# A change to a kernel

A Trainium2 kernel in raw Bass. Each change is traced through the code before it is run; then its result is given, and at the end why.

## The inputs

From the reference program:

~~~python
D_MODEL = 1024
BATCH = 1
SEQ = 512
DEPTH = 2
GRID_W = 64
CTX_LEN = 256
N_MIXERS = 3
DN_ALPHA = (2 * DEPTH) ** 0.25
DN_BETA = (8 * DEPTH) ** -0.25
LN_EPS = 1e-5
RK_HEAD = 64
RK_HEADS = D_MODEL // RK_HEAD
RK_DECAY_LORA = 64
RK_ICLR_LORA = 64
RK_GATE_LORA = 128
RK_DECAY_SCALE = math.exp(-0.5)
RK_GN_EPS = 64e-5
POOL_WINDOWS = (2, 4, 8, 16)
POOL_GROUP = D_MODEL // len(POOL_WINDOWS)
GDN_HEAD = 128
GDN_HEADS = D_MODEL // GDN_HEAD
GDN_CONV = 4
GDN_CHUNK = 64
GDN_NORM_EPS = 1e-6
GDN_IN = 4 * D_MODEL + 4 * GDN_HEADS
D_FF = 2816
N_EXPERTS = 8
TOP_K = 2
D_FF_EXPERT = 1408
N_RWKV_LAYERS = len(range(0, DEPTH, N_MIXERS))
N_POOL_LAYERS = len(range(1, DEPTH, N_MIXERS))
N_GDN_LAYERS = len(range(2, DEPTH, N_MIXERS))
N_DENSE_LAYERS = len(range(0, DEPTH, 2))
N_MOE_LAYERS = len(range(1, DEPTH, 2))
DEPTH_2 = 1
GLA_HEADS = 4
GLA_VAL_WIDTH = D_MODEL // 2
GLA_DV = GLA_VAL_WIDTH // GLA_HEADS
GLA_DK = GLA_DV // 2
GLA_KEY_WIDTH = GLA_HEADS * GLA_DK
def setup_inputs(seed=0):
    out = dict(first_inputs(seed))
    for name, value in second_inputs(seed + 1).items():
        if name != "x":
            out[name + "_2"] = value
    return out
def setup_inputs(seed=0):
    import zlib
    import numpy as np
    out = dict(_drawn_inputs(seed))
    spreads = {}
    factors = {'ctx': 2.813,
     'c_ctx': 2.87,
     'rk_lnx_b': 4.004,
     'moe_router_b': 3.148,
     'gla_norm_w_2': 9.849,
     'router_group_b_2': 12.626,
     'router_expert_b_2': 13.763,
     'final_norm_w_2': 8.029,
     'rk_k_k': 3.644,
     'norm2_w_2': 3.794}
    for name, (base, spread) in spreads.items():
        noise = np.random.default_rng([zlib.crc32(name.encode()), seed]).standard_normal(out[name].shape)
        drawn = base * np.exp(spread * noise) if base else spread * noise
        out[name] = jnp.asarray(drawn.astype(out[name].dtype))
    for name, factor in factors.items():
        out[name] = (out[name] * factor).astype(out[name].dtype)
    return out
~~~

## The kernel

This version passes the check below. Parts that the changes do not touch are left out, as marked.

~~~python
import math
from contextlib import ExitStack
import numpy as np
import concourse.bass as bass
from concourse import mybir
F32 = mybir.dt.float32
I32 = mybir.dt.int32
U32 = mybir.dt.uint32
ALU = mybir.AluOpType
ACT = mybir.ActivationFunctionType
AX = mybir.AxisListType
P = 128
D = 1024
KC = D // P
SEQ = 512
CTX = 256
TOK = CTX + SEQ
# ... lines 18 to 22 left out
LN_EPS = 1e-5
RMS_EPS = 1e-6
# ... lines 25 to 27 left out
RK_GN_EPS = 64e-5
CHUNK = 64
HG = 4
D_FF = 2816
# ... lines 32 to 93 left out
VECTORS = {}
def column(name, chunks):
    VECTORS[name] = (sum(n for _, n in VECTORS.values()), chunks)
# ... lines 97 to 107 left out
class Signal:
    HEAD = 128
    def __init__(self, sem, head=HEAD):
        self.sem, self.base = sem, head
    def at(self, n):
        return self.base + n
class Kit:
    pass
def build(nc, t, out):
    with ExitStack() as top:
# ... lines 118 to 120 left out
        def sb(name, shape, dt=F32, stack=top):
            return stack.enter_context(nc.sbuf_tensor(name, shape, dt))
        k.sb = sb
        sem = lambda name: Signal(top.enter_context(nc.semaphore(name)))
        dma_sem = lambda name: Signal(top.enter_context(nc.semaphore(name)), 0)
        k.ps = top.enter_context(nc.psum_tensor("ps", [P, 8, 512], F32))
        k.prod_a, k.prod_v, k.free_a, k.free_v = sem("prod_a"), sem("prod_v"), sem("free_a"), sem("free_v")
        k.a_for_t, k.v_for_t, k.a_for_v, k.v_for_a = sem("a_for_t"), sem("v_for_t"), sem("a_for_v"), sem("v_for_a")
        k.v_for_p, k.p_for_t, k.p_for_v = sem("v_for_p"), sem("p_for_t"), sem("p_for_v")
        k.used, k.normed = sem("used"), sem("normed")
        k.prep_t, k.prep_a, k.prep_v = sem("prep_t"), sem("prep_a"), sem("prep_v")
        k.passed, k.sp_passed = sem("passed"), sem("sp_passed")
        k.named = {"prod_a": k.prod_a, "prod_v": k.prod_v, "free_a": k.free_a, "free_v": k.free_v,
                   "a_for_t": k.a_for_t, "v_for_t": k.v_for_t, "p_for_t": k.p_for_t, "a_for_v": k.a_for_v,
                   "p_for_v": k.p_for_v, "v_for_a": k.v_for_a, "v_for_p": k.v_for_p, "used": k.used, "normed": k.normed,
                   "passed": k.passed, "sp_passed": k.sp_passed, "prep_t": k.prep_t, "prep_a": k.prep_a, "prep_v": k.prep_v}
        k.landed = [dma_sem(f"landed{n}") for n in range(6)]
        k.loaded = [dma_sem(f"loaded{n}") for n in range(8)]
        k.gathered = [dma_sem(f"gathered{n}") for n in range(2)]
        k.scattered, k.slots_back = dma_sem("scattered"), dma_sem("slots_back")
        k.stored = [sem(f"stored{n}") for n in range(2)]
        k.sq = sb("sq", [P, len(SQUARES), P])
        k.vec = sb("vec", [P, NVEC])
        k.mod = sb("mod", [P, 2, 6 * KC, 2])
        k.x = sb("x", [P, KC, SEQ])
        k.square = lambda name: k.sq[:, SQ[name], :]
        k.v = lambda name: k.vec[:, VECTORS[name][0]:VECTORS[name][0] + VECTORS[name][1]]
        k.eps = sb("eps", [P, 4])
        k.c2 = sb("c2", [P, KC, 2])
        k.router_w = {"moe": sb("moe_wr", [P, KC, 32]), "hier": sb("hier_wr", [P, KC, 64])}
        k.router_bias, k.iota = sb("router_bias", [P, 44]), sb("iota", [P, 40])
        k.tokid = sb("tokid", [P, NT], I32)
        k.router_in = top.enter_context(nc.semaphore("router_in"))
        def scratch(name, shape, dt=F32):
            return nc.dram_tensor(name, shape, dt, kind="Internal").ap()
        k.r_d, k.k_d, k.kk_d = (scratch(n, [P, KC, TOK]) for n in ("r_d", "k_d", "kk_d"))
# ... lines 157 to 169 stand in the diff
            wb = sb("wb_rk_w_o", [P, 2, KC, 512], stack=s)
            stage_rwkv_out(k, y, wb, t["rk_w_o"])
            stage_project_residual(k, wb, y, k.mod[:, 0, 2 * KC:3 * KC, 0])
        stage_ffn(k)
        stage_pool(k)
# ... lines 175 to 177 left out
        stage_second_moe(k)
        stage_output(k)
def own_signal(k, stack, name):
    signal = stack.enter_context(k.nc.semaphore(name))
    k.own_signals.append(signal)
# ... lines 183 to 298 stand in the diff
        xx = k.sb("xx", [P, KC, TOK], stack=s)
        mix = k.sb("mix", [P, 2, KC, TOK], stack=s)
        zero = k.sb("zero", [P, CTX], stack=s)
        slots = [wb2[:, 0, :, :], wb2[:, 1, :, :], k.x[:, :, :]]
        wl = k.sb("wl", [P, 2, KC, P], stack=s)
        vst = k.sb("rkv_out", [P, 4, D], stack=s)
        slot_stored = [own_signal(k, s, f"slot_stored{j}") for j in range(4)]
        st = vst[:, :, 0:TOK]
        RH, WH, KH, VH, AH, GH = range(6)
        order = [RH, KH, VH, WH, AH, GH]
        weight_of = {RH: 0, KH: 1, VH: 2}
        groups = {RH: KC, KH: KC, VH: TOK // P, WH: 1, AH: 1, GH: 1}
        first = {}
        for m in order:
            first[m] = sum(groups[q] for q in order[:order.index(m)])
# ... lines 314 to 320 stand in the diff
                    if n >= 3:
                        used = first[RH if n < 5 else KH] + (8 if n == 4 else 4)
                        sp.wait_ge(k.prod_a.sem, k.prod_a.at(used))
                    src = t["rk_w_rkv"][0, weight_of[m]].rearrange("(c p) n -> p c n", p=P)
                    sp.dma_start(slots[n % 3], src[:, :, n % 2 * 512:(n % 2 + 1) * 512]).then_inc(k.landed[n % 3].sem, 16)
                for n, (m, name) in enumerate(((WH, "rk_w1"), (AH, "rk_a1"), (GH, "rk_g1"))):
# ... lines 327 to 329 left out
                    if m == GH:
                        sp.dma_start(wl[:, slot, :, :], t[name][0].rearrange("(c p) n -> p c n", p=P)).then_inc(
                            k.landed[3 + n].sem, 16)
                    else:
                        for z in range(2):
                            sp.dma_start(wl[:, slot, :, z * RK_LORA:(z + 1) * RK_LORA],
                                         t[name][0, z].rearrange("(c p) n -> p c n", p=P)).then_inc(
                                k.landed[3 + n].sem, 16)
                load_routers(k, sp)
            @block.vector
            def _(dve):
# ... lines 341 to 351 left out
                def differences(c):
                    grid = lambda m: m[:, c, CTX:TOK].rearrange("p (r w) -> p r w", w=GRID_W)
                    d, g = grid(xx), grid(h)
                    W, R = GRID_W, ROWS
# ... lines 356 to 371 left out
                for c in range(-2, KC):
# ... lines 373 to 378 left out
                    ins = dve.drain()
                    if c >= 0:
                        ins.then_inc(chunk_mixed, 1)
# ... lines 382 to 384 left out
                a, b = slice(0, KC // 2), slice(KC // 2, KC)
# ... lines 386 to 388 left out
                minus(xx[:, b, CTX - 1:CTX], None, h[:, b, CTX - 1:CTX])
                dve.drain()
                for n in range(1, len(order)):
                    if n >= 2:
                        dve.wait_ge(k.prod_a.sem, k.prod_a.at(first[order[n - 1]]))
# ... lines 394 to 399 stand in the diff
                    pe.wait_ge(k.landed[half_of_r].sem, k.landed[half_of_r].at(16))
                    for c in range(KC):
                        if half_of_r == 0:
                            pe.wait_ge(chunk_mixed, c + 1)
                        for g in range(4):
                            if half_of_r and c == 0:
                                pe.wait_ge(k.free_a.sem, k.free_a.at(g + 1))
                            mm = pe.matmul(k.ps[:, 2 * g, :], slots[half_of_r][:, c, g * P:(g + 1) * P],
                                           mix[:, 0, c, CTX:TOK], start=c == 0, stop=c == KC - 1)
                            if c == KC - 1:
                                mm.then_inc(k.prod_a.sem, 1)
                for n, m in enumerate(order[1:], 1):
                    pe.wait_ge(k.v_for_t.sem, k.v_for_t.at(n))
                    x = mix[:, n % 2, :, :]
                    if m in weight_of:
                        halves = [2 * weight_of[m], 2 * weight_of[m] + 1]
                        for n in halves:
                            pe.wait_ge(k.landed[n % 3].sem, k.landed[n % 3].at(16 * (n // 3 + 1)))
                    else:
                        q = 3 + hid[m]
                        pe.wait_ge(k.landed[q].sem, k.landed[q].at(16 if m == GH else 32))
# ... lines 421 to 437 left out
            def _(act):
                act.wait_ge(k.v_for_a.sem, k.v_for_a.at(1))
                act.dma_start(k.r_d[:, :, 0:CTX], zero[:, :].unsqueeze(1).to_broadcast([P, KC, CTX])).then_inc(
                    k.loaded[1].sem, 16)
                for m in order:
                    for g in range(groups[m]):
                        number = first[m] + g
                        act.wait_ge(k.prod_a.sem, k.prod_a.at(number + 1))
                        if m == RH:
                            banks = k.ps[:, number % 4 * 2:number % 4 * 2 + 1, :]
                            slot = st[:, number % 4, 0:SEQ]
                        elif m != VH:
                            banks = k.ps[:, number % 4 * 2:number % 4 * 2 + 2, 0:half]
                            slot = st[:, number % 4, :]
                        else:
                            banks = k.ps[:, number % 4 * 2:number % 4 * 2 + 2, :]
# ... lines 454 to 457 left out
                        act.activation(slot.rearrange("p (a b) -> p a b", a=1 if m == RH else 2), banks, f,
                                       scale=0.5 if m == GH else 1.0)
                        act.drain().then_inc(k.free_a.sem, 1)
                        if m == VH:
                            dst = k.v_d[g * P:(g + 1) * P, :]
                        elif m in hid:
                            dst = k.hid_d[hid[m]]
                        elif m == RH:
                            dst = k.r_d[:, g, CTX:TOK]
                        else:
                            dst = k.k_d[:, g, :]
                        act.dma_start(dst, slot).then_inc(slot_stored[number % 4], 16)
# ... lines 470 to 472 left out
        k.prod_a.base += total
        k.free_a.base += total
        k.v_for_t.base += len(order) - 1
        k.v_for_a.base += 1
        k.loaded[1].base += 16
# ... lines 478 to 484 stand in the diff
    with ExitStack() as s:
        kk = k.sb("kk", [P, KC, TOK], stack=s)
        sqr = k.sb("kk_sq", [P, 2, TOK], stack=s)
        norm = k.sb("kk_norm", [H, 2, half], stack=s)
        rows = k.sb("kk_rows", [H, D], stack=s)
        halves = lambda m: m.rearrange("p (a b) -> p a b", a=2)
        with nc.Block() as block:
            @block.sync
            def _(sp):
                for n in range(2):
                    sp.dma_start(kk[:, n * 4:n * 4 + 4, :], k.k_d[:, n * 4:n * 4 + 4, :]).then_inc(k.loaded[n].sem, 16)
                sp.dma_start(rows[:, :], t["head_rows"]).then_inc(k.loaded[2].sem, 16)
                for n in range(2):
                    sp.wait_ge(k.v_for_t.sem, k.v_for_t.at(1 + 4 * (n + 1)))
                    sp.dma_start(k.kk_d[:, n * 4:n * 4 + 4, :], kk[:, n * 4:n * 4 + 4, :]).then_inc(k.stored[n].sem, 16)
                for n in range(2):
                    sp.wait_ge(k.stored[n].sem, k.stored[n].at(16))
            @block.vector
            def _(dve):
                for c in range(KC):
                    dve.wait_ge(k.loaded[c // 4].sem, k.loaded[c // 4].at(16))
                    dve.tensor_scalar(kk[:, c, :], kk[:, c, :], k.v("k_k")[:, c:c + 1], None, ALU.mult).then_inc(
                        k.v_for_a.sem, 1)
                dve.wait_ge(k.a_for_v.sem, k.a_for_v.at(1))
                dve.tensor_scalar(norm[:, :, :], norm[:, :, :], 1e-12, None, ALU.max)
                dve.drain()
                dve.reciprocal(norm[:, :, :], norm[:, :, :])
                dve.drain().then_inc(k.v_for_t.sem, 1)
                for c in range(KC):
                    dve.wait_ge(k.prod_v.sem, k.prod_v.at(c + 1))
# ... lines 515 to 520 stand in the diff
                    act.wait_ge(k.v_for_a.sem, k.v_for_a.at(c + 1))
                    act.wait_ge(k.prod_a.sem, k.prod_a.at(c - 1))
                    act.activation(sqr[:, c % 2, :], kk[:, c, :], ACT.Square).then_inc(k.a_for_t.sem, 1)
                act.wait_ge(k.prod_a.sem, k.prod_a.at(KC))
                act.activation(norm[:, :, :], k.ps[0:H, 0:2, 0:half], ACT.Sqrt).then_inc(k.a_for_v.sem, 1)
            @block.tensor
            def _(pe):
                for c in range(KC):
                    pe.wait_ge(k.a_for_t.sem, k.a_for_t.at(c + 1))
                    for part in range(2):
# ... lines 531 to 536 stand in the diff
                    for part in range(2):
                        mm = pe.matmul(k.ps[:, 2 + c % 3 * 2 + part, 0:half], rows[:, c * P:(c + 1) * P],
                                       norm[:, part, :], start=True, stop=True)
                    mm.then_inc(k.prod_v.sem, 1)
    for n in range(3):
        k.loaded[n].base += 16
    for n in range(2):
        k.stored[n].base += 16
# ... lines 545 to 550 left out
def stage_rwkv_scan(k, y):
# ... lines 552 to 558 left out
    with ExitStack() as s:
        def sb(name, shape):
            return k.sb(name, shape, stack=s)
        def sem(name):
            return own_signal(k, s, name)
# ... lines 564 to 578 left out
        wb, ub = sb("wb", [P, D]), sb("ub", [P, D])
# ... lines 580 to 585 left out
        turned, tok_taken = sem("turned"), sem("tok_taken")
# ... lines 587 to 590 left out
        decay_ps, rate_ps, sums_ps = sem("decay_ps"), sem("rate_ps"), sem("sums_ps")
# ... lines 592 to 597 left out
        def need(engine, signal, count):
            if count > 0:
                engine.wait_ge(signal, count)
# ... lines 601 to 629 left out
        def wide(name, side):
# ... lines 631 to 635 left out
        BEFORE = ("c_before0", "c_before1")
        with nc.Block() as block:
            @block.sync
            def _(sp):
                def load_tile(n):
# ... lines 641 to 643 left out
                    for m, src in enumerate((k.r_d, k.k_d, k.kk_d)):
                        sp.dma_start(rkk[:, m, :, :], src[:, :, at0:at0 + P]).then_inc(rkk_landed, 16)
# ... lines 646 to 669 left out
            def _(pe):
# ... lines 671 to 678 left out
                def turn(m, banks):
                    for c in range(KC):
                        mm = pe.transpose(k.ps[:, banks + c // 4, c % 4 * P:c % 4 * P + P], m[:, c, :],
                                          k.square("ident"))
                    mm.then_inc(turned, 1)
# ... lines 684 to 1066 left out
def stage_rwkv_out(k, y, wb, w):
    nc, t = k.nc, k.t
    H = D // RK_HEAD
    with ExitStack() as s:
        def sb(name, shape):
            return k.sb(name, shape, stack=s)
# ... lines 1073 to 1077 left out
        rows, rstd = sb("o_rows", [H, D]), sb("o_rstd", [H, SEQ])
# ... lines 1079 to 1094 left out
            def _(pool):
                for n in (0, 1):
                    pool.wait_ge(k.loaded[n].sem, k.loaded[n].at(16))
                for c in range(KC):
                    pool.tensor_tensor(r[:, c, :], r[:, c, :], kf[:, c, :], ALU.mult).then_inc(k.p_for_v.sem, 1)
# ... lines 1100 to 1216 left out
def stage_project_residual(k, wb, z, gate, alpha=DN_ALPHA):
    with k.nc.Block() as block:
        @block.sync
        def _(sp):
            for signal in k.own_signals:
                sp.sem_clear(signal)
            k.own_signals.clear()
        @block.tensor
        def _(pe):
            for o in range(KC):
                if o % 4 == 0:
                    pe.wait_ge(k.landed[o // 4].sem, k.landed[o // 4].at(16))
                for c in range(KC):
                    mm = pe.matmul(k.ps[:, o, :], wb[:, o // 4, c, o % 4 * P:o % 4 * P + P], z[:, c, :],
                                   start=c == 0, stop=c == KC - 1)
                mm.then_inc(k.prod_v.sem, 1)
# ... lines 1233 to 1254 left out
            def _(sp):
                if prefetch:
                    prefetch(sp)
# ... lines 1258 to 1301 left out
        def _(dve):
            for c in range(KC):
                dve.tensor_scalar(dst[:, c, :], k.x[:, c, :], k.mod[:, layer, (part + 1) * KC + c, 0:1],
                                  k.mod[:, layer, part * KC + c, 0:1], ALU.mult, ALU.add)
class LateModulation:
    def __init__(self, k, stack):
        self.k, self.wide = k, 6 * D
        self.part_sum = k.sb("ada_part_sum", [P, self.wide], stack=stack)
        self.summed, self.turned = (own_signal(k, stack, f"late_{n}") for n in ("summed", "turned"))
    def turn(self, pe):
        k = self.k
        pe.wait_ge(self.summed, 1)
        for q in range(6 * KC):
            mm = pe.matmul(k.ps[:, 2, 2 * q:2 * q + 2], self.part_sum[:, q * P:(q + 1) * P], k.square("ones")[:, 0:2],
                           start=True, stop=True)
        mm.then_inc(self.turned, 1)
    def place(self, dve):
# ... lines 1319 to 1324 left out
        for part in (1, 4):
            m = m1[:, part * KC:(part + 1) * KC, :]
            dve.tensor_scalar(m, m, 1.0, None, ALU.add)
def stage_ffn(k):
    nc, t = k.nc, k.t
    width = 2 * P
    pieces = D_FF // width
    FC = D_FF // P
    with ExitStack() as s:
# ... lines 1334 to 1341 left out
        with ExitStack() as s1:
            h = k.sb("ffn_h", [P, KC, SEQ], stack=s1)
            wb = k.sb("ffn_wb", [P, 2, 2, KC, width], stack=s1)
            th = k.sb("ffn_th", [P, 2, SEQ], stack=s1)
            w13 = [t[n][0].rearrange("(c p) n -> p c n", p=P) for n in ("ffn_w1", "ffn_w3")]
            def load_first(sp):
                for j in range(2):
                    for q in range(2):
                        sp.dma_start(wb[:, j, q, :, :], w13[q][:, :, j * width:(j + 1) * width]).then_inc(
                            k.landed[2 * j + q].sem, 16)
# ... lines 1352 to 1355 left out
            with nc.Block() as block:
                @block.gpsimd
                def _(pool):
                    pool.memset(zero[:, :], 0.0)
                    pool.drain()
                    for rows, n in ((k.hier_out_d[32 * 64:47 * 64, :], 15), (k.moe_out_d[8 * 152:8 * 152 + 6 * 256, :], 24)):
                        pool.dma_start(rows.rearrange("(p r) n -> p r n", p=64),
                                       zero[:, :].unsqueeze(1).to_broadcast([64, n, D])).then_inc(filled, 16)
                    pool.wait_ge(filled, 32)
                @block.sync
                def _(sp):
                    def piece(i, j):
                        sp.wait_ge(k.prod_a.sem, i * 4 + k.prod_a.at(2 * (j - 1)))
                        for q in range(2):
                            sp.dma_start(wb[:, j, q, :, :], w13[q][:, :, bass.ds(i * (2 * width) + j * width, width)])\
                                .then_inc(k.landed[2 * j + q].sem, 16)
# ... lines 1372 to 1378 left out
                def _(pe):
                    def piece(i, j):
                        for q in range(2):
                            pe.wait_ge(k.landed[2 * j + q].sem, i * 16 + k.landed[2 * j + q].at(16))
# ... lines 1383 to 1396 left out
                def _(act):
                    def chunk(i, e):
                        act.wait_ge(k.prod_a.sem, i * 4 + k.prod_a.at(e + 1))
                        act.wait_ge(k.free_v.sem, i * 4 + k.free_v.at(e - 1))
                        act.activation(th[:, e % 2, :], k.ps[:, 2 * (e % 4), :], ACT.Tanh, scale=0.5).then_inc(
# ... lines 1402 to 1408 left out
                def _(dve):
                    def chunk(i, e):
                        dst = g[:, bass.ds(i * 4 + e, 1), :].rearrange("p a n -> p (a n)")
# ... lines 1412 to 1417 left out
                    with dve.Fori(0, pieces // 2) as i:
                        for e in range(4):
                            chunk(i, e)
                    for e in range(2):
                        chunk(pieces // 2, e)
# ... lines 1423 to 1425 left out
            for j in range(2):
                for q in range(2):
                    k.landed[2 * j + q].base += 16 * ((pieces + 1 - j) // 2)
        modulation = LateModulation(k, s)
        rows_in = s.enter_context(ExitStack())
        late, part_sum = k.sb("ada_late", [P, 2, modulation.wide], stack=rows_in), modulation.part_sum
        late_landed = [own_signal(k, s, f"late_landed{j}") for j in range(2)]
        late_used = own_signal(k, s, "late_used")
# ... lines 1434 to 1444 stand in the diff
                    load_down(sp, o)
            @block.tensor
            def _(pe):
                for o in range(KC):
                    j = o % 4
                    pe.wait_ge(wd_landed[j], 16 * (o // 4 + 1))
                    pe.wait_ge(k.free_v.sem, k.free_v.at(o - 3))
                    for c in range(FC):
                        mm = pe.matmul(k.ps[:, j, :], wd[:, j, c, :], g[:, c, :], start=c == 0, stop=c == FC - 1)
                    mm.then_inc(k.prod_v.sem, 1)
            @block.vector
            def _(dve):
                dve.tensor_scalar(k.x[:, :, :], k.x[:, :, :], DN_ALPHA, None, ALU.mult)
                dve.drain()
                gate = k.mod[:, 0, 5 * KC:6 * KC, 0]
                def add_late(c):
                    dve.wait_ge(late_landed[c % 2], 16 * (c // 2 + 1))
                    if c == 0:
                        ins = dve.tensor_scalar(part_sum[:, :], late[:, 0, :], k.c2[:, 0, 0:1], None, ALU.mult)
                    else:
                        ins = dve.scalar_tensor_tensor(part_sum[:, :], late[:, c % 2, :], k.c2[:, c, 0:1], part_sum[:, :],
                                                       ALU.mult, ALU.add)
                    ins.then_inc(late_used, 1)
                    dve.drain()
                for o in range(KC):
                    if o == KC - 2:
                        add_late(KC - 2)
                        add_late(KC - 1)
                        dve.drain().then_inc(modulation.summed, 1)
# ... lines 1474 to 1482 left out
        stage_layer_norm(k, 0, 1, late=modulation)
def stage_pool(k):
    nc, t = k.nc, k.t
    PAD = max(POOL_WINDOWS) // 2
    W = GRID_W + 2 * PAD
    GC = KC // len(POOL_WINDOWS)
    with ExitStack() as s:
        def sb(name, shape):
            return k.sb(name, shape, stack=s)
# ... lines 1492 to 1497 left out
        with nc.Block() as block:
            @block.sync
            def _(sp):
                sp.dma_start(inv[:, :, :].rearrange("p a b -> p (a b)"), t["pool_counts"]).then_inc(k.loaded[0].sem, 16)
                for g in range(len(POOL_WINDOWS)):
                    sp.dma_start(wp[:, g, :, :], t["pool_w"][0, g].rearrange("(c p) n -> p c n", p=P)).then_inc(
                        k.loaded[1].sem, 16)
            @block.vector
            def _(dve):
# ... lines 1507 to 1511 left out
                for g, window in enumerate(POOL_WINDOWS):
# ... lines 1513 to 1515 left out
                    src, size, lo, hi, n = pad[0], 1, 0, W, 1
                    while size < window:
                        dst = pad[n]
# ... lines 1519 to 1527 left out
                        src, size, n = dst, 2 * size, 3 - n
# ... lines 1529 to 1557 left out
    for dst, src in by_row:
# ... lines 1559 to 1562 left out
class Routing:
    def __init__(self, k, stack, name, E, B, BO, OVER, nlog, bias_at, grouped, zeros, token_rows, out_d):
# ... lines 1565 to 1570 left out
        def sb(n, shape, dt=F32):
            return k.sb(f"{name}_{n}", shape, dt, stack=stack)
# ... lines 1573 to 1578 left out
def overflow(engine, r, body, left_out=None):
# ... lines 1580 to 1588 left out
def list_tokens(k, r, pool):
    E, B, OVER, R = r.E, r.B, r.over_blocks, r.token_rows[0]
# ... lines 1591 to 1596 left out
    for dst, src in ((r.slot_token[:, 2:], r.slots_d[2 * R:E * B]), (r.over_token[:, :], r.slots_d[E * B:E * B + OVER * r.BO])):
        pool.dma_start(dst, src.rearrange("(b p) a -> p (b a)", p=dst.shape[0]),
                       allow_slow_non_contiguous=True).then_inc(k.slots_back.sem, 16)
# ... lines 1600 to 1602 left out
def overflow_pairs(engine, r, body, left_out=None):
# ... lines 1604 to 1613 left out
def route(k, r, h):
    nc, t = k.nc, k.t
    E, B, BO, OVER, NLOG = r.E, r.B, r.BO, r.over_blocks, r.nlog
# ... lines 1617 to 1626 left out
    def sb(n, shape, dt=F32, stack=None):
        return k.sb(f"{r.name}_{n}", shape, dt, stack=stack)
    with ExitStack() as s:
        row = sb("row", [P, 2, D], stack=s)
        place, place_b = sb("place", [P, NT, 4], stack=s), sb("place_b", [P, NT, 4], stack=s)
# ... lines 1632 to 1639 left out
        part = sb("part", [P, NT, 8], stack=s)
        top = sb("top", [P, NT, 8], stack=s)
# ... lines 1642 to 1648 left out
        both = sb("both", [P, NT, E], stack=s)
# ... lines 1650 to 1655 left out
        with nc.Block() as block:
            @block.sync
            def _(sp):
                sp.wait_ge(k.v_for_p.sem, k.v_for_p.at(1))
                sp.dma_start(slots_d.rearrange("(p b) a -> p (b a)", p=r.zeros[0]), zero[:, :]).then_inc(k.loaded[4].sem, 16)
                sp.wait_ge(k.loaded[4].sem, k.loaded[4].at(16))
# ... lines 1662 to 1727 left out
            def _(dve):
# ... lines 1729 to 1745 left out
                if grouped:
# ... lines 1747 to 1761 left out
                    for g in range(4):
                        src = log[:, :, 4 + 8 * g:12 + 8 * g]
# ... lines 1764 to 1859 left out
            def _(pool):
                for j in range(2):
                    pool.wait_ge(k.stored[j].sem, k.stored[j].at(32))
                pool.wait_ge(k.v_for_p.sem, k.v_for_p.at(2))
# ... lines 1864 to 1877 left out
            def _(pool):
                for q in range(NT):
                    pool.wait_ge(k.prod_v.sem, k.prod_v.at(q - 1))
                    for j in range(2):
                        pool.indirect_dma_start(
                            out=yg[:, q % 2, j, :], out_offset=None, in_=r.out_d,
                            in_offset=bass.IndirectOffsetOnAxis(ap=r.dest[:, 2 * q + j:2 * q + j + 1], axis=0)
                        ).then_inc(k.gathered[q % 2].sem, 16)
# ... lines 1886 to 1925 left out
def stage_hier(k, h):
    nc, t = k.nc, k.t
    E, F, B = 32, 512, 64
    PAIRS = E // 2
    RING_H = 8
    w_gate, w_up, w_down = (t[n][0] for n in ("expert_w_gate_2", "expert_w_up_2", "expert_w_down_2"))
    with ExitStack() as keep:
        def sb(n, shape, dt=F32, stack=keep):
            return k.sb(f"hier_{n}", shape, dt, stack=stack)
        def sem(n):
            return own_signal(k, keep, f"hier_{n}")
# ... lines 1937 to 1943 left out
            wb = sb("wb", [P, RING_H, 4096], stack=blocks)
# ... lines 1945 to 1974 left out
            th = sb("th", [P, 2, 256], stack=blocks)
# ... lines 1976 to 2180 left out
def stage_first_moe(k):
    nc, t = k.nc, k.t
    E, F, B, T = 8, 1408, 152, 76
    BO, TO, OB = 256, 128, 6
    FC = F // P
    RING_M = 6
    SLABS = [min(4, FC - n) for n in range(0, FC, 4)]
# ... lines 2188 to 2191 left out
        def sb(n, shape, dt=F32, stack=keep):
            return k.sb(f"moe_{n}", shape, dt, stack=stack)
        def sem(n):
            return own_signal(k, keep, f"moe_{n}")
# ... lines 2196 to 2216 left out
            wb = sb("wb", [P, RING_M, 4096], stack=blocks)
            landed = [sem(f"landed{n}") for n in range(RING_M)]
            gate_ps, up_ps, down_used = sem("gate_ps"), sem("up_ps"), sem("down_used")
            def load(sp, j, slot, e, signal):
                c, n = piece_shape(j)
                sp.dma_start(wb[:, slot, 0:c * n].rearrange("p (c n) -> p c n", c=c), piece_source(j, e)).then_inc(signal, 16)
# ... lines 2223 to 2249 left out
            th, hT = sb("th", [P, 2, BO], stack=blocks), sb("hT", [P, FC, BO], stack=blocks)
# ... lines 2251 to 2527 left out
def stage_rms_norm(k, dst, weight, sync=None):
# ... lines 2529 to 2535 left out
            def _(act):
                for c in range(KC):
                    act.activation(sqr[:, c, :], k.x[:, c, :], ACT.Square).then_inc(k.a_for_t.sem, 1)
                act.wait_ge(k.prod_a.sem, k.prod_a.at(1))
                act.activation(rstd[:, :], k.ps[:, 0, :], ACT.Sqrt, scale=1.0 / D, bias=k.eps[:, 2:3]).then_inc(
                    k.a_for_v.sem, 1)
            @block.tensor
            def _(pe):
                for c in range(KC):
                    pe.wait_ge(k.a_for_t.sem, k.a_for_t.at(c + 1))
                    mm = pe.matmul(k.ps[:, 0, :], k.square("ones"), sqr[:, c, :], start=c == 0, stop=c == KC - 1)
                mm.then_inc(k.prod_a.sem, 1)
            @block.vector
            def _(dve):
                dve.wait_ge(k.a_for_v.sem, k.a_for_v.at(1))
                dve.reciprocal(rstd[:, :], rstd[:, :])
                dve.drain()
                for c in range(KC):
                    dve.scalar_tensor_tensor(dst[:, c, :], k.x[:, c, :], weight[:, c:c + 1], rstd[:, :],
                                             ALU.mult, ALU.mult).then_inc(k.normed.sem, 1)
# ... lines 2556 to 2562 left out
    pieces = [("fm", 0, 0), ("tm", 0, 512), ("fm", 1, 1024), ("fm", 2, att), ("fm", 3, att + 512), ("tm", 1, att + 1024)]
    with ExitStack() as s:
        u = k.sb("in_u", [P, KC, SEQ], stack=s)
        wb = k.sb("in_wb", [P, 3, KC, 512], stack=s)
        wl = k.sb("in_wl", [P, KC, 2 * GLA_RANK], stack=s)
        src = t["w_in_2"][0].rearrange("(c p) n -> p c n", p=P)
        def load(sp, n):
            col = pieces[n][2]
            sp.dma_start(wb[:, n % 3, :, :], src[:, :, col:col + 512]).then_inc(k.landed[n % 3].sem, 16)
# ... lines 2572 to 2578 left out
            def _(sp):
                for n in range(3, len(pieces)):
                    sp.wait_ge(k.prod_a.sem, k.prod_a.at(4 * (n - 2)))
                    load(sp, n)
# ... lines 2583 to 2602 left out
            def _(act):
                for n, (kind, q, _) in enumerate(pieces):
                    for g in range(4):
                        e = 4 * n + g
                        act.wait_ge(k.prod_a.sem, k.prod_a.at(e + 1))
                        act.activation((fm[q] if kind == "fm" else tm[q])[:, g, :], k.ps[:, e % 6, :], ACT.Copy)\
                            .then_inc(k.a_for_t.sem, 1)
            @block.vector
            def _(dve):
                dve.memset(lr[:, :], 1.0)
                dve.drain()
                dve.wait_ge(k.prod_v.sem, k.prod_v.at(1))
                for d in range(2):
                    dve.tensor_copy(lr[32 * d:32 * d + GLA_RANK, :], k.ps[32 * d:32 * d + GLA_RANK, 6, :])
# ... lines 2617 to 2622 left out
def stage_mixers(k, qk, gg, gv, lr, q_, k_, v, mixed, wb, w):
    nc, t = k.nc, k.t
    KK = GLA_KEY // P
    BEFORE = {0: ("le", "gt"), 1: ("ge", "lt")}
# ... lines 2627 to 2631 left out
        def sb(name, shape):
            return k.sb(name, shape, stack=s)
        def sem(name):
            return own_signal(k, s, "mx_" + name)
# ... lines 2636 to 2645 left out
        S = sb("gl_S", [P, 2, 3, KK * GLA_DV])
# ... lines 2647 to 2664 left out
            def _(pool):
                pool.memset(S[:, :, :, :], 0.0)
                pool.memset(o, 0.0)
            @block.tensor
            def _(pe):
                def turn(n):
                    need(pe, turned_taken, n - 3)
                    pe.matmul(k.ps[:, 4 + n % 4, :], k.square("rope"), (q_, k_)[n // HC][:, n % HC, :], start=True,
                              stop=True).then_inc(turned_ps, 1)
# ... lines 2674 to 2721 left out
        def place(st):
            d, i = st % 2, st // 2
            return d, i if d == 0 else NT - 1 - i
        sums_ps, exped, featured = sem("sums_ps"), sem("exped"), sem("featured")
        ends_ps, ends_taken, scores_ps, masked = sem("ends_ps"), sem("ends_taken"), sem("scores_ps"), sem("masked")
        state_new, out_ps, out_added = sem("state_new"), sem("out_ps"), sem("out_added")
        att_ps, scaled, highest, att_exped, summed = sem("att_ps"), sem("scaled"), sem("highest"), sem("att_exped"), sem("summed")
# ... lines 2729 to 2942 left out
            def _(act):
                act.activation(la[:, :, :], o, ACT.Square).then_inc(squared, 1)
                act.activation(az[:, :, :], gg, ACT.Tanh, scale=0.5)
                act.drain().then_inc(tanhed, 1)
                act.wait_ge(square_ps, 1)
                act.activation(mz[:, :, :], k.ps[:, 0:GLA_HEADS, :], ACT.Sqrt, scale=1.0 / GLA_DV, bias=k.eps[:, 2:3])
                act.drain().then_inc(rooted, 1)
            @block.tensor
            def _(pe):
                pe.wait_ge(squared, 1)
                for h in range(GLA_HEADS):
                    mm = pe.matmul(k.ps[:, h, :], k.square("ones"), la[:, h, :], start=True, stop=True)
                mm.then_inc(square_ps, 1)
# ... lines 2956 to 2998 left out
    both = np.concatenate([np.asarray(inputs["ctx"])[0], np.asarray(inputs["x"])[0]], axis=0)
    a["xT"] = np.ascontiguousarray(both.T.reshape(KC, P, TOK).transpose(1, 0, 2))
    columns = {
        "c": inputs["c"], "c_ctx": inputs["c_ctx"], "k_k": inputs["rk_k_k"], "k_a": inputs["rk_k_a"],
        "r_k": inputs["rk_r_k"], "lnx_g": inputs["rk_lnx_g"], "lnx_b": inputs["rk_lnx_b"],
        "pool_scale": inputs["pool_scale"], "norm1": inputs["norm1_w_2"], "norm2": inputs["norm2_w_2"],
        "final_norm": inputs["final_norm_w_2"], "gla_norm": inputs["gla_norm_w_2"],
    }
# ... lines 3007 to 3040 left out
~~~

## The check

Each version is built for the chip and then run in the instruction-level simulator with its race detector on. The run must end, and the outputs must be finite and agree with the reference within bounds. A version can fail by a data race, a semaphore race, a deadlock, NaN or inf, wrong values, a read of memory that it has not written, or a refusal by the build. The simulator fills memory that was never written with NaN and refuses most reads of bytes that still belong to an earlier tile.

## Change 1, to the kernel above

~~~diff
--- before.py
+++ after.py
@@ -157,13 +157,14 @@
         k.v_d = scratch("v_d", [TOK, D])
         k.hid_d = scratch("hid_d", [3, P, TOK])
         k.hier_out_d, k.moe_out_d = scratch("hier_out", [47 * 64, D]), scratch("moe_out", [8 * 152 + 6 * 256, D])
-        stage_load(k)
         with ExitStack() as s:
-            h = sb("h", [P, KC, TOK], stack=s)
-            wb = k.sb("wb_rkv", [P, 2, KC, 512], stack=s)
-            stage_modulation(k, h, wb)
-            stage_rwkv_features(k, h, wb)
-        stage_key_directions(k)
+            rest = RestOfModulation(k, s)
+            with ExitStack() as s1:
+                h = sb("h", [P, KC, TOK], stack=s1)
+                wb = k.sb("wb_rkv", [P, 2, KC, 512], stack=s1)
+                stage_modulation(k, h, wb)
+                stage_rwkv_features(k, h, wb, rest)
+            stage_key_directions(k, rest)
         with ExitStack() as s:
             y = sb("y", [P, KC, SEQ], stack=s)
             stage_rwkv_scan(k, y)
@@ -183,116 +184,131 @@
     return signal
 def chunkwise(vec, tokens):
     return vec.unsqueeze(2).to_broadcast([P, vec.shape[1], tokens])
-def stage_load(k):
-    with k.nc.Block() as block:
-        @block.sync
-        def _(sp):
-            sp.dma_start(k.sq[:, :, :].rearrange("p a b -> p (a b)"), k.t["squares"]).then_inc(k.loaded[0].sem, 16)
-            sp.dma_start(k.vec[:, :], k.t["vectors"]).then_inc(k.loaded[1].sem, 16)
-            for s in [*k.named.values(), *k.stored]:
-                sp.sem_inc(s.sem, Signal.HEAD)
-            for n in range(2):
-                sp.wait_ge(k.loaded[n].sem, k.loaded[n].at(16))
-        @block.vector
-        def _(dve):
-            for n, eps in enumerate((RK_GN_EPS, LN_EPS, RMS_EPS, 1.0)):
-                dve.memset(k.eps[:, n:n + 1], eps)
-            for w in k.router_w.values():
-                dve.memset(w[:, :, :], 0.0)
-    for n in range(2):
-        k.loaded[n].base += 16
 def stage_modulation(k, h, next_wb):
-    wide = 6 * D
+    wide = 2 * D
     groups = wide // 512
-    banks = groups // 4
-    ring = 4
     with ExitStack() as s:
         def sem(name):
             return own_signal(k, s, name)
-        wb = k.sb("wb_ada", [P, ring, wide], stack=s)
-        cp = k.sb("ada_cp", [P, 2, KC], stack=s)
+        wb = k.sb("wb_ada", [P, KC, wide], stack=s)
         th = k.sb("th", [P, 2, KC], stack=s)
-        rows = k.sb("mod_rows", [P, banks * 512], stack=s)
+        rows = k.sb("mod_rows", [P, 512], stack=s)
         c2 = k.c2
-        cond_landed, cond_tanh, cond_ready = sem("cond_landed"), sem("cond_tanh"), sem("cond_ready")
-        ada_landed = [sem(f"ada_landed{j}") for j in range(ring)]
-        row_group_used = sem("row_group_used")
-        rows_ready, mod_turned = sem("rows_ready"), sem("mod_turned")
-        rows_cleared = sem("rows_cleared")
+        vec_landed, sq_landed = sem("vec_landed"), sem("sq_landed")
+        cond_tanh, cond_ready = sem("cond_tanh"), sem("cond_ready")
+        ada_landed = [sem(f"ada_landed{c}") for c in range(KC)]
+        sums_ps, rows_ready, mod_turned = sem("sums_ps"), sem("rows_ready"), sem("mod_turned")
         with k.nc.Block() as block:
             @block.sync
             def _(sp):
-                src = k.t["ada_w"][0].rearrange("(p c) n -> p c n", c=KC)
-                for n in range(KC):
-                    if n >= ring:
-                        sp.wait_ge(row_group_used, n + 1 - ring)
-                    sp.dma_start(wb[:, n % ring, :], src[:, n, :]).then_inc(ada_landed[n % ring], 16)
+                sp.dma_start(k.vec[:, :], k.t["vectors"]).then_inc(vec_landed, 16)
+                for c in range(KC):
+                    sp.dma_start(wb[:, c, :], k.t["ada_w"][0, c * P:(c + 1) * P, 0:wide]).then_inc(ada_landed[c], 16)
+                sp.dma_start(k.sq[:, :, :].rearrange("p a b -> p (a b)"), k.t["squares"]).then_inc(sq_landed, 16)
                 sp.dma_start(h[:, :, :], k.t["xT"]).then_inc(k.loaded[0].sem, 16)
                 src = k.t["rk_w_rkv"][0, 0].rearrange("(c p) n -> p c n", p=P)
                 for n in range(2):
                     sp.dma_start(next_wb[:, n, :, :], src[:, :, n * 512:(n + 1) * 512]).then_inc(k.landed[n].sem, 16)
+                for signal in [*k.named.values(), *k.stored]:
+                    sp.sem_inc(signal.sem, Signal.HEAD)
                 sp.wait_ge(k.loaded[0].sem, k.loaded[0].at(16))
             @block.scalar
             def _(act):
+                act.wait_ge(vec_landed, 16)
                 for z, name in enumerate(("c", "c_ctx")):
-                    at = VECTORS[name][0]
-                    for n in range(KC):
-                        act.dma_start(cp[n * 16:(n + 1) * 16, z, :],
-                                      k.t["vectors"][:, at + n:at + n + 1].rearrange("(q j) a -> q (j a)", j=KC),
-                                      allow_slow_non_contiguous=True).then_inc(cond_landed, 16)
-                act.wait_ge(cond_landed, 2 * KC * 16)
-                act.activation(th[:, :, :], cp[:, :, :], ACT.Tanh, scale=0.5).then_inc(cond_tanh, 1)
-                act.wait_ge(rows_cleared, 1)
-                act.wait_ge(row_group_used, KC)
+                    act.activation(th[:, z, :], k.v(name), ACT.Tanh, scale=0.5)
+                act.drain().then_inc(cond_tanh, 1)
+                act.wait_ge(sums_ps, 1)
                 for g in range(2, 4):
-                    act.activation(rows[32 * g:32 * g + 2, :].rearrange("p (a b) -> p a b", a=banks),
-                                   k.ps[32 * g:32 * g + 2, 0:banks, :], ACT.Copy)
+                    act.activation(rows[32 * g:32 * g + 2, :], k.ps[32 * g:32 * g + 2, 0, :], ACT.Copy)
                 act.drain().then_inc(rows_ready, 1)
             @block.vector
             def _(dve):
+                for n, eps in enumerate((RK_GN_EPS, LN_EPS, RMS_EPS, 1.0)):
+                    dve.memset(k.eps[:, n:n + 1], eps)
+                for w in k.router_w.values():
+                    dve.memset(w[:, :, :], 0.0)
                 dve.memset(rows[:, :], 0.0)
                 dve.wait_ge(cond_tanh, 1)
-                for z in range(2):
-                    dve.scalar_tensor_tensor(c2[:, :, z], th[:, z, :], 1.0, cp[:, z, :], ALU.add, ALU.mult)
-                dve.drain().then_inc(rows_cleared, 1)
-                dve.tensor_scalar(c2[:, :, :], c2[:, :, :], 0.5, None, ALU.mult).then_inc(cond_ready, 1)
-                dve.wait_ge(row_group_used, KC)
+                for z, name in enumerate(("c", "c_ctx")):
+                    dve.scalar_tensor_tensor(c2[:, :, z], th[:, z, :], 1.0, k.v(name), ALU.add, ALU.mult)
+                dve.drain()
+                dve.tensor_scalar(c2[:, :, :], c2[:, :, :], 0.5, None, ALU.mult)
+                dve.drain().then_inc(cond_ready, 1)
+                dve.wait_ge(sums_ps, 1)
                 for g in range(2):
-                    dve.tensor_copy(rows[32 * g:32 * g + 2, :].rearrange("p (a b) -> p a b", a=banks),
-                                    k.ps[32 * g:32 * g + 2, 0:banks, :])
+                    dve.tensor_copy(rows[32 * g:32 * g + 2, :], k.ps[32 * g:32 * g + 2, 0, :])
                 dve.drain().then_inc(rows_ready, 1)
                 dve.wait_ge(mod_turned, 1)
-                for b in range(banks):
-                    dve.tensor_tensor(
-                        k.mod[:, 0, b * 16:(b + 1) * 16, :].rearrange("p (g o) z -> p g o z", o=4),
-                        k.ps[:, 6, b * 32:(b + 1) * 32].rearrange("p (o g z) -> p g o z", g=4, z=2),
-                        k.v("ada_b0")[:, b * 16:(b + 1) * 16].rearrange("p (g o) -> p g o", o=4)
-                        .unsqueeze(3).to_broadcast([P, 4, 4, 2]), ALU.add)
+                dve.tensor_tensor(
+                    k.mod[:, 0, 0:2 * KC, :].rearrange("p (g o) z -> p g o z", o=4),
+                    k.ps[:, 1, 0:32].rearrange("p (o g z) -> p g o z", g=4, z=2),
+                    k.v("ada_b0")[:, 0:2 * KC].rearrange("p (g o) -> p g o", o=4)
+                    .unsqueeze(3).to_broadcast([P, 4, 4, 2]), ALU.add)
                 dve.drain()
-                for part in (1, 4):
-                    m = k.mod[:, 0, part * KC:(part + 1) * KC, :]
-                    dve.tensor_scalar(m, m, 1.0, None, ALU.add)
+                m = k.mod[:, 0, KC:2 * KC, :]
+                dve.tensor_scalar(m, m, 1.0, None, ALU.add)
             @block.tensor
             def _(pe):
                 picked = k.square("ident").rearrange("p (g r) -> p g r", g=4)[:, :, 0:2]
                 pe.wait_ge(cond_ready, 1)
                 for c in range(KC):
-                    pe.wait_ge(ada_landed[c % ring], 16 * (c // ring + 1))
-                    for b in range(banks):
-                        for g in range(4):
-                            at = (4 * b + g) * 512
-                            mm = pe.matmul(k.ps[32 * g:32 * g + 2, b, :], c2[:, c, :], wb[:, c % ring, at:at + 512],
-                                           start=c == 0, stop=c == KC - 1)
-                    mm.then_inc(row_group_used, 1)
+                    pe.wait_ge(ada_landed[c], 16)
+                    for g in range(groups):
+                        mm = pe.matmul(k.ps[32 * g:32 * g + 2, 0, :], c2[:, c, :], wb[:, c, g * 512:(g + 1) * 512],
+                                       start=c == 0, stop=c == KC - 1)
+                mm.then_inc(sums_ps, 1)
+                pe.wait_ge(sq_landed, 16)
                 pe.wait_ge(rows_ready, 2)
-                for b in range(banks):
-                    for o in range(4):
-                        at = b * 32 + o * 8
-                        mm = pe.matmul(k.ps[:, 6, at:at + 8], rows[:, b * 512 + o * P:b * 512 + (o + 1) * P], picked,
-                                       start=True, stop=True)
+                for o in range(4):
+                    mm = pe.matmul(k.ps[:, 1, o * 8:(o + 1) * 8], rows[:, o * P:(o + 1) * P], picked, start=True, stop=True)
                 mm.then_inc(mod_turned, 1)
     k.loaded[0].base += 16
-def stage_rwkv_features(k, h, wb2):
+class RestOfModulation:
+    BLOCK = 512
+    RING = 3
+    def __init__(self, k, stack):
+        self.k, self.wide, self.skipped = k, 4 * D, 2 * D
+        self.part_sum = k.sb("ada_rest_sum", [P, self.wide], stack=stack)
+        self.landed = [own_signal(k, stack, f"rest_landed{j}") for j in range(self.RING)]
+        self.used, self.summed, self.turned = (own_signal(k, stack, f"rest_{n}") for n in ("used", "summed", "turned"))
+        self.pieces = KC * self.wide // self.BLOCK
+    def columns(self, n):
+        at = n // KC * self.BLOCK
+        return slice(at, at + self.BLOCK)
+    def load(self, pool, ring, n):
+        rows, at = n % KC * P, self.skipped + self.columns(n).start
+        if n >= self.RING:
+            pool.wait_ge(self.used, n + 1 - self.RING)
+        pool.dma_start(ring[:, n % self.RING, :], self.k.t["ada_w"][0, rows:rows + P, at:at + self.BLOCK]).then_inc(
+            self.landed[n % self.RING], 16)
+    def add(self, dve, ring, n):
+        c, dst = n % KC, self.part_sum[:, self.columns(n)]
+        dve.wait_ge(self.landed[n % self.RING], 16 * (n // self.RING + 1))
+        if c == 0:
+            ins = dve.tensor_scalar(dst, ring[:, n % self.RING, :], self.k.c2[:, c, 0:1], None, ALU.mult)
+        else:
+            ins = dve.scalar_tensor_tensor(dst, ring[:, n % self.RING, :], self.k.c2[:, c, 0:1], dst, ALU.mult, ALU.add)
+        ins.then_inc(self.used, 1)
+        done = dve.drain()
+        if n == self.pieces - 1:
+            done.then_inc(self.summed, 1)
+    def turn(self, pe, at):
+        pe.wait_ge(self.summed, 1)
+        for q in range(4 * KC):
+            mm = pe.matmul(self.k.ps[:, at, 384 + 2 * q:384 + 2 * q + 2], self.part_sum[:, q * P:(q + 1) * P],
+                           self.k.square("ones")[:, 0:2], start=True, stop=True)
+        mm.then_inc(self.turned, 1)
+    def place(self, dve, at):
+        k = self.k
+        dve.wait_ge(self.turned, 1)
+        dve.tensor_tensor(k.mod[:, 0, 2 * KC:6 * KC, :],
+                          k.ps[:, at, 384:384 + 8 * KC].rearrange("p (q z) -> p q z", z=2),
+                          k.v("ada_b0")[:, 2 * KC:6 * KC].unsqueeze(2).to_broadcast([P, 4 * KC, 2]), ALU.add)
+        dve.drain()
+        m = k.mod[:, 0, 4 * KC:5 * KC, :]
+        dve.tensor_scalar(m, m, 1.0, None, ALU.add)
+def stage_rwkv_features(k, h, wb2, rest):
     nc, t = k.nc, k.t
     half = TOK // 2
     with ExitStack() as s:
@@ -314,7 +330,13 @@
         total = sum(groups.values())
         hid = {WH: 0, AH: 1, GH: 2}
         chunk_mixed = own_signal(k, s, "chunk_mixed")
+        ring = k.sb("ada_rest", [P, rest.RING, rest.BLOCK], stack=s)
+        added_after = {1: (0, 16), 2: (16, 40), 3: (40, rest.pieces)}
         with nc.Block() as block:
+            @block.gpsimd
+            def _(pool):
+                for n in range(rest.pieces):
+                    rest.load(pool, ring, n)
             @block.sync
             def _(sp):
                 for n, m in list(enumerate((RH, RH, KH, KH, VH, VH)))[2:]:
@@ -394,6 +416,8 @@
                     for c in range(KC):
                         blend(n, c)
                     dve.drain().then_inc(k.v_for_t.sem, 1)
+                    for piece in range(*added_after.get(n, (0, 0))):
+                        rest.add(dve, ring, piece)
             @block.tensor
             def _(pe):
                 for half_of_r in range(2):
@@ -478,7 +502,7 @@
         for j in range(5):
             k.landed[j].base += 32
         k.landed[5].base += 16
-def stage_key_directions(k):
+def stage_key_directions(k, rest):
     nc, t = k.nc, k.t
     half = TOK // 2
     H = D // RK_HEAD
@@ -515,6 +539,7 @@
                     b = 2 + c % 3 * 2
                     dve.tensor_tensor(halves(kk[:, c, :]), halves(kk[:, c, :]), k.ps[:, b:b + 2, 0:half],
                                       ALU.mult).then_inc(k.v_for_t.sem, 1)
+                rest.place(dve, 0)
             @block.scalar
             def _(act):
                 for c in range(KC):
@@ -531,6 +556,7 @@
                         mm = pe.matmul(k.ps[0:H, part, 0:half], k.square("head_of")[:, c * H:(c + 1) * H],
                                        sqr[:, c % 2, part * half:(part + 1) * half], start=c == 0, stop=c == KC - 1)
                     mm.then_inc(k.prod_a.sem, 1)
+                rest.turn(pe, 0)
                 pe.wait_ge(k.loaded[2].sem, k.loaded[2].at(16))
                 for c in range(KC):
                     pe.wait_ge(k.v_for_t.sem, k.v_for_t.at(max(1, c - 1)))
@@ -1434,11 +1460,10 @@
         with nc.Block() as block:
             @block.scalar
             def _(act):
-                rows = t["ada_w"][1].rearrange("(p c) n -> p c n", c=KC)
                 for c in range(KC):
                     if c >= 2:
                         act.wait_ge(late_used, c - 1)
-                    act.dma_start(late[:, c % 2, :], rows[:, c, :]).then_inc(late_landed[c % 2], 16)
+                    act.dma_start(late[:, c % 2, :], t["ada_w"][1, c * P:(c + 1) * P, :]).then_inc(late_landed[c % 2], 16)
             @block.sync
             def _(sp):
                 for o in range(4, KC):
~~~

### Trace

1. Hunks in order.
   - `build`: `stage_load` goes. `rest = RestOfModulation(k, s)` is made in an outer stack around features and key directions, and `h`/`wb` move to an inner stack.
   - `stage_modulation`: two parts instead of six (`wide = 2 * D`), `wb_ada` [P, 8, 2048], `rows` [P, 512], PSUM banks 0 and 1, new semaphores. It takes over the loads of vec and squares, the `HEAD` increments and the memsets of eps and router weights.
   - `RestOfModulation`: `ada_rest_sum` [P, 4096], semaphores `landed[3]`, `used`, `summed`, `turned`; PSUM bank argument `at`, columns 384 to 447.
   - Features: `ring` [P, 3, 512], a gpsimd load loop, DVE `rest.add` calls.
   - Key directions: `rest.place(dve, 0)` and `rest.turn(pe, 0)`.
   - FFN: the late `ada_w` rows become `c*P:(c+1)*P`.

2. Layout of the contraction. Before, `cp[n*16+q, z, j]` took vector element n*128+q*8+j, which is p*8+j, and matched `"(p c) n -> p c n"`. Now `k.v(name)` column c at partition p is element c*128+p, and `ada_w[0, c*P:(c+1)*P, ...]` puts row c*128+p on partition p. The two agree. `add_late` also reads `k.c2[:, c, 0:1]`, so the FFN hunk had to change, and it did. This closes.

3. First modulation. `sp` loads vec, eight ada slices, squares, xT and two weight halves. ACT waits `vec_landed`, writes `th`, and drains into `cond_tanh`. DVE reads `k.v(name)` after `cond_tanh`, so it is ordered behind vec through ACT. `c2` is written, drained, scaled in place and drained into `cond_ready`.
   - PE, c=0: waits `ada_landed[0]` 16; four groups go to `ps[32g:32g+2, 0, :]`. c=7 stops them and increments `sums_ps`.
   - Do the four open groups in bank 0 clear one another? They sit in separate 32-partition quadrants, and the Trainium skill (PSUM) states such groups are independent. ACT reads quadrants 2 and 3 and DVE 0 and 1, both after `sums_ps`.
   - `rows` memset precedes `cond_tanh`'s wait on DVE, and ACT writes rows only after `sums_ps`, which follows DVE's `cond_ready`.
   - The turn gives bank 1 column o*8+g*2+z, and the rearrange `p (o g z) -> p g o z` places it at chunk 4g+o, which is columns g*512+o*128. Correct. `sq_landed` is awaited before `picked` is used.

4. Are the `HEAD` increments late? Stage modulation uses only own semaphores, `k.loaded[0]` and `k.landed`, the last two with base 0. The first printed uses of `k.v_for_t`, `k.prod_a` and so on come in features, after the block holding `sem_inc` ends. `k.loaded[1]` no longer gains 16, and its base no longer moves. The removed loads' waits went with them.

5. Ring of the rest. `pieces` = 8*4096/512 = 64.
   - n=0,1,2: no wait, slots 0,1,2. n=3: waits `used` ≥ 1, slot 0, freed by piece 0. n=40: waits `used` ≥ 38, slot 1, last read by piece 37. n=63: `used` ≥ 61, slot 0, piece 60.
   - DVE for n=3 waits `landed[0]` ≥ 32; n=63 waits `landed[0]` ≥ 352 = 16*22. Only one DMA per slot semaphore is in flight.
   - The in-place sum is separated by `dve.drain()` each piece. n=8 starts columns 512 with `c == 0`, so every column is first written, not read. The last column block is 3584 to 4095; the source column ends at 2048+4096 = 6144, in bounds.
   - `added_after` covers 0–15, 16–39, 40–63 at n=1,2,3, and the DVE loop runs n to 5. Could it deadlock? Pool waits only on DVE's `used`, DVE on Pool's landings; PE's products for chunk n depend on `v_for_t` already incremented before the adds. No cycle.

6. Names and space. `part_sum` belongs to the outer stack, so it outlives `ring`, which is freed after the last add. Features grows by 16384+6144 bytes: `h` 24576, `wb` 32768, `xx` 24576, `mix` 49152, `zero` 1024, `wl` 8192, `rkv_out` 16384, new 22528, about 179200 in all. The squares' count, `NVEC` and some allocations are left out, so the total cannot be formed. The semaphore name `sums_ps` recurs in the scan after its first stack closed; whether a name may recur is not shown and does not carry the verdict.

7. `place` and `turn` as arithmetic. For q the matmul gives, at output partition p, the sum over partitions of `part_sum[:, q*P+p]`, in both z columns. q=0 writes columns 384–385 and q=31 writes 446–447, matching `384:384 + 8*KC` = 384:448. Part 4 receives +1, and parts 2 to 5 are used in printed lines with z = 0. The `start=True` on disjoint columns accumulates nothing, and the norm sums in bank 0 are already complete; data bytes stay.

8. Who else touches bank 0 at that time? In key directions `half` = 384, H = 16. PE accumulates the norms with `pe.matmul(k.ps[0:H, part, 0:half], ...)` into banks 0 and 1, and the last c ends `mm.then_inc(k.prod_a.sem, 1)`. ACT then does `act.wait_ge(k.prod_a.sem, k.prod_a.at(KC))` and `act.activation(norm[:, :, :], k.ps[0:H, 0:2, 0:half], ACT.Sqrt)`: it reads bank 0, partitions 0–15.
   PE's next instructions are `rest.turn(pe, 0)`. Its only wait is `pe.wait_ge(self.summed, 1)`, raised by DVE in the previous block, so it passes at once. PE then issues 32 matmuls to `k.ps[:, 0, 384+2q:...]`, all 128 partitions of bank 0, quadrant 0 included.

9. Does anything order those matmuls with ACT's read? ACT signals the read's end through `k.a_for_v`, which DVE awaits, and DVE raises `k.v_for_t`. PE waits on `k.v_for_t` ≥ 1 only in the later product loop, after `turn`. `loaded[2]` is also awaited after. So no edge runs from ACT's read to the turn, and ACT starts on the very increment after which PE proceeds.
   Do the disjoint columns (0–383 against 384–447) save it? The Trainium skill (PSUM) says they do not: a TensorE write and a ScalarE read on one bank × quadrant collide even at disjoint columns, and colliding reads return wrong data.

10. Remaining places. DVE's `place` reads bank 0 after `turned` and after eight `prod_v` waits, while PE's products use banks 2 to 7, so it meets nobody there. `late` keeps its semaphores; the row slices `t["ada_w"][1, c*P:(c+1)*P, :]` fit [P, 6144].

11. Weighing. Layout, ring and modulation arithmetic close. The fault found is the unordered pair in bank 0, quadrant 0: PE's `turn` writes against ACT's `Sqrt` read, both released by the same `prod_a` increment. No schedule is required to separate them, and the natural timing overlaps them. The forecast is a PSUM bank conflict reported as a data race in the key-directions stage.

Verdict before the run: it fails with a data race (chance of passing: 9 in 100).

### Result

The version failed with a data race.

~~~text
PsumBankConflict: PSUM bank conflict (core 0): Activation READ(ps) and the earlier PE WRITE(ps) both use PSUM bank 0, partitions 0-31, and nothing orders them: the earlier instruction is PE instruction #398 and engine Activation is only synchronized with PE instructions through #388.
Prior Instruction I-1282 :  PE Matmult out=[dt.float32@ps_set+402:[[4096, 128], [1, 2]]] in=[dt.float32@sq_set+128:[[2560, 128], [1, 2]], dt.float32@ada_rest_sum_set+1152:[[4096, 128], [1, 128]]] start_tensor_calc=True stop_tensor_calc=True tile_size=(128, 128) tile_position=(0, 0) 
Current Instruction I-1245 : ACT Activation wait:S[prod_a]>=161 out=[dt.float32@kk_norm_set:[[768, 16], [1, 768]]] in=[dt.float32@ps_set:[[4096, 16], [512, 2], [1, 384]], 0, 1, 0] func=ActivationFunctionType.Sqrt  update:S[a_for_v]++1
~~~

## Why change 1 failed

Another version passed the same check. Against the failing version (the hunks that bear on the fault; 2 others are left out):

~~~diff
--- before.py
+++ after.py
@@ -296,14 +297,14 @@
     def turn(self, pe, at):
         pe.wait_ge(self.summed, 1)
         for q in range(4 * KC):
-            mm = pe.matmul(self.k.ps[:, at, 384 + 2 * q:384 + 2 * q + 2], self.part_sum[:, q * P:(q + 1) * P],
+            mm = pe.matmul(self.k.ps[:, at, 2 * q:2 * q + 2], self.part_sum[:, q * P:(q + 1) * P],
                            self.k.square("ones")[:, 0:2], start=True, stop=True)
         mm.then_inc(self.turned, 1)
     def place(self, dve, at):
         k = self.k
         dve.wait_ge(self.turned, 1)
         dve.tensor_tensor(k.mod[:, 0, 2 * KC:6 * KC, :],
-                          k.ps[:, at, 384:384 + 8 * KC].rearrange("p (q z) -> p q z", z=2),
+                          k.ps[:, at, 0:8 * KC].rearrange("p (q z) -> p q z", z=2),
                           k.v("ada_b0")[:, 2 * KC:6 * KC].unsqueeze(2).to_broadcast([P, 4 * KC, 2]), ALU.add)
         dve.drain()
         m = k.mod[:, 0, 4 * KC:5 * KC, :]
@@ -529,6 +530,7 @@
                     dve.wait_ge(k.loaded[c // 4].sem, k.loaded[c // 4].at(16))
                     dve.tensor_scalar(kk[:, c, :], kk[:, c, :], k.v("k_k")[:, c:c + 1], None, ALU.mult).then_inc(
                         k.v_for_a.sem, 1)
+                rest.place(dve, 7)
                 dve.wait_ge(k.a_for_v.sem, k.a_for_v.at(1))
                 dve.tensor_scalar(norm[:, :, :], norm[:, :, :], 1e-12, None, ALU.max)
                 dve.drain()
@@ -539,7 +541,6 @@
                     b = 2 + c % 3 * 2
                     dve.tensor_tensor(halves(kk[:, c, :]), halves(kk[:, c, :]), k.ps[:, b:b + 2, 0:half],
                                       ALU.mult).then_inc(k.v_for_t.sem, 1)
-                rest.place(dve, 0)
             @block.scalar
             def _(act):
                 for c in range(KC):
@@ -550,13 +551,13 @@
                 act.activation(norm[:, :, :], k.ps[0:H, 0:2, 0:half], ACT.Sqrt).then_inc(k.a_for_v.sem, 1)
             @block.tensor
             def _(pe):
+                rest.turn(pe, 7)
                 for c in range(KC):
                     pe.wait_ge(k.a_for_t.sem, k.a_for_t.at(c + 1))
                     for part in range(2):
                         mm = pe.matmul(k.ps[0:H, part, 0:half], k.square("head_of")[:, c * H:(c + 1) * H],
                                        sqr[:, c % 2, part * half:(part + 1) * half], start=c == 0, stop=c == KC - 1)
                     mm.then_inc(k.prod_a.sem, 1)
-                rest.turn(pe, 0)
                 pe.wait_ge(k.loaded[2].sem, k.loaded[2].at(16))
                 for c in range(KC):
                     pe.wait_ge(k.v_for_t.sem, k.v_for_t.at(max(1, c - 1)))
~~~

In key directions, the eighth norm product raises `prod_a`, which releases ACT's `Sqrt` read of `k.ps[0:H, 0:2, 0:half]`. PE runs straight on into `rest.turn(pe, 0)`, whose only wait, `self.summed`, was raised by DVE in the previous block. The first PE wait on `v_for_t`, which follows ACT's read through `a_for_v`, stands after the turn.

The message fits: `ps_set+402` is 384 + 2*9 and `ada_rest_sum_set+1152` is 9*128, so the write is q = 9. It is PE instruction #398, while ACT is synchronized only through #388, the last norm product. The columns differ (0–383 against 402–403) but the bank and quadrant 0–31 are shared.

The repair issues `rest.turn(pe, 7)` before the norm loop and places from bank 7 before DVE's `norm` work. PE's c = 2 product, the first in bank 7, waits for a `v_for_t` value that DVE raises after `place`. This cures it.

The rule, one bank × quadrant whatever the columns, comes from the message and the Trainium skill's PSUM page. That page measures TensorE write against ScalarE read as a collision with mostly wrong reads, so an overlap harms a chip too. Before change 1 the key-directions stage had no turn, and the only PE matmuls after its norm sums used banks 2 to 7.

The trace in hindsight. Steps 8 and 9 decided it, with the right pair and the right missing edge. Step 4 is false in "`k.loaded[1]` no longer gains 16, and its base no longer moves": only the removed `stage_load` share went, while features still does `.then_inc(k.loaded[1].sem, 16)` for the zero store and `k.loaded[1].base += 16`. That slip bore on nothing. Step 11 is inexact in "both released by the same `prod_a` increment": only ACT waits on it, while PE raises it and runs on, as step 9 has it. Step 6 could form no space total, because allocations are left out, and left the reused name `sums_ps` open; the run got as far as key directions, so the build accepted both. The failing run does not reach the values of step 7; the passing version keeps that arithmetic with columns shifted to 0–63.

To carry over. When a change adds matmuls to a PSUM bank that another engine still reads, look for a wait by PE on the end of that read; disjoint columns in the same bank and quadrant do not replace it.
